# A change to a kernel

A Trainium2 kernel in raw Bass. Each change is traced through the code before it is run; then its result is given, and at the end why.

## The inputs

From the reference program:

~~~python
D_MODEL = 1024
BATCH = 1
SEQ = 512
DEPTH = 2
DEC_BATCH = 1
DEC_SEQ = 32
PAST_LEN = 256
CHUNK = 64
HEAD_DIM = 64
N_HEADS_A = 8
N_HEADS_B = 8
WIDTH_A = N_HEADS_A * HEAD_DIM
WIDTH_B = N_HEADS_B * HEAD_DIM
MIX_WIDTH = WIDTH_A + WIDTH_B
IDX_HEADS = 8
IDX_DIM = 64
TOPK_MAX = 256
Q_BLOCK = 128
N_BUCKETS = 32
T5_MAX_DISTANCE = 128
D_FF = 2816
CONV_WIDTH = 3
EPS = 1e-6
PROJ_SPLITS = (WIDTH_A, WIDTH_A, WIDTH_A, WIDTH_B, WIDTH_B, WIDTH_B, IDX_HEADS * IDX_DIM, IDX_DIM, IDX_HEADS)
PROJ_WIDTH = 3 * WIDTH_A + 3 * WIDTH_B + IDX_HEADS * IDX_DIM + IDX_DIM + IDX_HEADS
kernel_name = "hybrid_stickbreaking_dsa_convffn_step"
_drawn_inputs = setup_inputs
def setup_inputs(seed: int = 0) -> dict:
    key = jax.random.key(seed)
    ks = jax.random.split(key, 20)
    f32 = jnp.float32
    nrm = lambda k, shape, s=1.0: jax.random.normal(k, shape, f32) * s
    return {
        "x_prompt": nrm(ks[0], (BATCH, SEQ, D_MODEL)),
        "x_sample": nrm(ks[1], (DEC_BATCH, DEC_SEQ, D_MODEL)),
        "cache_a_k": nrm(ks[2], (DEPTH, DEC_BATCH, PAST_LEN, N_HEADS_A, HEAD_DIM)),
        "cache_a_v": nrm(ks[3], (DEPTH, DEC_BATCH, PAST_LEN, N_HEADS_A, HEAD_DIM)),
        "cache_b_k": nrm(ks[4], (DEPTH, DEC_BATCH, PAST_LEN, N_HEADS_B, HEAD_DIM)),
        "cache_b_v": nrm(ks[5], (DEPTH, DEC_BATCH, PAST_LEN, N_HEADS_B, HEAD_DIM)),
        "cache_idx_k": nrm(ks[6], (DEPTH, DEC_BATCH, PAST_LEN, IDX_DIM)),
        "state_ffn_conv": nrm(ks[7], (DEPTH, DEC_BATCH, CONV_WIDTH - 1, 2 * D_FF)),
        "rel_bias": nrm(ks[8], (N_BUCKETS, N_HEADS_B), 0.5),
        "norm1": 1.0 + nrm(ks[9], (DEPTH, D_MODEL), 0.01),
        "w_in": nrm(ks[10], (DEPTH, D_MODEL, PROJ_WIDTH), D_MODEL ** -0.5),
        "q_norm": 1.0 + nrm(ks[11], (DEPTH, HEAD_DIM), 0.01),
        "k_norm": 1.0 + nrm(ks[12], (DEPTH, HEAD_DIM), 0.01),
        "w_out": nrm(ks[13], (DEPTH, MIX_WIDTH, D_MODEL), MIX_WIDTH ** -0.5),
        "norm2": 1.0 + nrm(ks[14], (DEPTH, D_MODEL), 0.01),
        "w_up": nrm(ks[15], (DEPTH, D_MODEL, 2 * D_FF), D_MODEL ** -0.5),
        "conv_w": nrm(ks[16], (DEPTH, CONV_WIDTH, 2 * D_FF), CONV_WIDTH ** -0.5),
        "conv_b": nrm(ks[17], (DEPTH, 2 * D_FF), 0.01),
        "w_down": nrm(ks[18], (DEPTH, D_FF, D_MODEL), D_FF ** -0.5),
    }
def setup_inputs(seed=0):
    import zlib
    import numpy as np
    out = dict(_drawn_inputs(seed))
    spreads = {}
    factors = {'q_norm': 8.0, 'k_norm': 6.074, 'norm2': 3.924, 'conv_b': 4.445}
    for name, (base, spread) in spreads.items():
        noise = np.random.default_rng([zlib.crc32(name.encode()), seed]).standard_normal(out[name].shape)
        drawn = base * np.exp(spread * noise) if base else spread * noise
        out[name] = __import__('jax').numpy.asarray(drawn.astype(out[name].dtype))
    for name, factor in factors.items():
        out[name] = (out[name] * factor).astype(out[name].dtype)
    return out
~~~

## The kernel

This version passes the check below. Parts that the changes do not touch are left out, as marked.

~~~python
from contextlib import ExitStack
import math
import numpy as np
import concourse.bass as bass
from concourse import mybir
F32 = mybir.dt.float32
F32R = mybir.dt.float32r
BF16 = mybir.dt.bfloat16
ALU = mybir.AluOpType
ACT = mybir.ActivationFunctionType
P = 128
DM, SEQ, DEPTH, DEC, PAST = 1024, 512, 2, 32, 256
CHUNK, HD, NH, IDX_HEADS = 64, 64, 8, 8
DFF = 2816
EPS = 1e-6
N_BUCKETS, T5_MAX = 32, 128
TOK = SEQ + DEC
HALF = TOK // 2
KT = DM // P
PAIRS = NH // 2
QB = SEQ // P
KS = PAST + DEC
SKB = 3
TOPK_P = min(256, SEQ // 4)
TOPK_S = min(256, (PAST + DEC) // 4)
FT = DFF // P
PARTS = [8, 8, FT - 16]
UFT = 2 * FT
BIG = float(2.0 ** 100)
OUTSIDE = -3.0e38
TAKEN = -3.35e38
TAKEN_MAX = -3.2e38
LINE = 640
REL0 = 511
ZCAP = 40.0
COLS = [SEQ - c * P for c in range(QB)]
COFF = [sum(COLS[:c]) for c in range(QB)]
WOFF = [sum((b + 1) * P for b in range(c)) for c in range(QB + 1)]
def t5_bucket_of(rel):
    half, exact = N_BUCKETS // 2, N_BUCKETS // 4
    base = half if rel > 0 else 0
    n = abs(rel)
    if n < exact:
        return base + n
    large = exact + int(np.float32(np.log(np.float32(n / exact)) / np.float32(math.log(T5_MAX / exact)))
                        * np.float32(half - exact))
    return base + min(large, half - 1)
def constants():
    k, q = np.arange(P)[:, None], np.arange(P)[None, :]
    ident = (k == q)
    f = np.stack([ident, -(k >= q).astype(np.float32), -np.ones((P, P)), np.ones((P, P)),
                  (k // HD == q // HD), (k + q == P - 1)]).astype(np.float32)
    rep = (k % DEC == q % DEC) & (k < DEC)
    b = np.stack([ident, np.where(k >= q, -BIG, 0.0), rep]).astype(np.float32)
    hot = np.zeros((N_BUCKETS, LINE), np.float32)
    for r in range(LINE):
        hot[t5_bucket_of(r - REL0), r] = 1.0
    return f, b, hot
class Events:
    def __init__(self, sem, keys, by=1):
        self.sem = sem
        self.nth = {k: (i + 1) * by for i, k in enumerate(keys)}
        assert len(self.nth) == len(keys) and keys
        self.per_layer = len(keys) * by
    def at(self, layer, key, this_layer=True):
        return layer * self.per_layer + (self.per_layer * this_layer + self.nth[key])
    def last(self, layer, key):
        return layer * self.per_layer + self.nth[key]
def product(kind, i):
    return [("G", kind, i, 0), ("G", kind, i, 1)]
B_TILES = [(h, b) for h in range(NH) for b in range(QB)] + [("s", 0), ("s", 1)]
def a_phase():
    fill = [("aq", 1), ("ak", 1), ("aq", 2), ("ak", 2), ("aq", 3), ("ak", 3), ("bv", 0), ("bv", 1), ("bv", 2)]
    halves = [half for u in fill for half in product(*u)]
    turn = [("T", "ak", 0)]
    def take():
        half = halves.pop(0)
        if half[3] == 0:
            return [half]
        unit = half[1:3]
        if unit[0] in ("ak", "bv"):
            turn.append(("T", *unit))
        return [half, ("E", *unit)]
    def turned():
        return [turn.pop(0)] if turn else []
    s = []
    for h in range(NH - 2):
        s += [("AZ", h)] + take() + turned() + take() + [("AP", h), ("TOPK", 2), ("AS", h)]
        s += take() + [("AW", h), ("TOPK", 2)] + turned()
    assert not halves and not turn
    bq, bk, bv = product("bq", 0), product("bk", 0), product("bv", 3)
    s += [("AZ", 6), bq[0], bq[1], ("E", "bq", 0), ("S", "bq", 0), ("AP", 6), ("TOPK", 1), ("AS", 6)]
    s += [("N", "bq", 0), ("Y", "bq", 0), bk[0], ("AW", 6), ("AZ", 7), ("M", "bq", 0), bk[1], ("E", "bk", 0), ("S", "bk", 0)]
    s += [bv[0], ("AP", 7), ("TOPK", 1), ("AS", 7), ("N", "bk", 0), ("Y", "bk", 0), bv[1], ("AW", 7), ("M", "bk", 0)]
    s += [("ASZ",), ("E", "bv", 3), ("T", "bv", 3), ("T", "bk", 0), ("TOPK", 2), ("ASS",), ("TOPK", 99)]
    return s
def b_phase():
    extra = {i: [] for i in range(len(B_TILES) + 2)}
    late = {i: [] for i in range(len(B_TILES) + 2)}
    for p in range(1, PAIRS):
        i = 8 * (p - 1)
        halves = product("bq", p)
        extra[i] += [halves[0]]
        extra[i + 1] += [halves[1], ("E", "bq", p), ("S", "bq", p)]
        late[i + 2] += [("N", "bq", p)]
        halves = product("bk", p)
        extra[i + 3] += [halves[0], ("Y", "bq", p)]
        late[i + 3] += [("M", "bq", p)]
        extra[i + 4] += [halves[1], ("E", "bk", p), ("S", "bk", p)]
        late[i + 5] += [("N", "bk", p)]
        extra[i + 6] += [("Y", "bk", p)]
        late[i + 6] += [("M", "bk", p)]
        late[i + 7] += [("T", "bk", p)]
    n = len(B_TILES)
    for j in range(KT // 2):
        extra[25 + j] += [("O", j)]
    extra[n - 1] += [("G", "wo", 0, 0)]
    extra[n] += [("G", "wo", 1, 0)]
    s = []
    for i in range(n + 2):
        if i <= n:
            s += [("BL", i)]
        s += extra[i]
        if i >= 3 and B_TILES[i - 3][1] == QB - 1:
            s += [("BV", B_TILES[i - 3][0])]
        if i >= 2:
            s += [("BT", i - 2)]
        if i < n:
            s += [("BX", i)]
        s += late[i]
    s += [("BV", "s")]
    return s
def schedule():
    s = [("par",), ("kc", "a"), ("kc", "b"), ("kci",)]
    s += [("X", 1, j) for j in range(KT)]
    s += product("ik", 0) + [("R", 1, j) for j in range(KT)] + [("Y", "R", 1), ("M", "R", 1), ("E", "ik", 0)]
    s += product("iq", 0) + [("E", "iq", 0), ("T", "ik", 0)]
    for p in range(1, PAIRS):
        s += product("iq", p) + [("IDX", p - 1), ("E", "iq", p)]
    pend = [("IDX", PAIRS - 1)]
    for p in range(PAIRS):
        s += product("av", p) + pend + [("E", "av", p)]
        pend = [("T", "av", p)]
    s += product("aq", 0) + pend + [("E", "aq", 0), ("TOPK", 3)] + product("ak", 0) + [("E", "ak", 0), ("TOPK", 1)]
    s += a_phase()
    s += b_phase()
    s += [("O", j) for j in range(KT // 2, KT)]
    s += [("G", "wo", 0, 1), ("E", "wo", 0), ("X", 2, 0), ("G", "wo", 1, 1), ("E", "wo", 1), ("X", 2, 1)]
    for m in range(2, KT):
        halves = product("wo", m)
        s += [halves[0], ("R", 2, m - 2), halves[1], ("E", "wo", m), ("X", 2, m)]
    f = 0
    for part, n in enumerate(PARTS):
        for j in range(n):
            s += product("ua", f + j)
            if f + j == 0:
                s += [("R", 2, KT - 2), ("R", 2, KT - 1), ("Y", "R", 2), ("M", "R", 2)]
            s += [("E", "ua", f + j)] + product("ug", f + j) + [("E", "ug", f + j), ("F", f + j)]
        for m in range(KT):
            s += product("wd", part * KT + m) + [("E", "wd", part * KT + m)]
        f += n
    s += [("tail",)]
    out, n = [("L", 0), ("L", 1), ("C", 0), ("L", 2), ("C", 1), ("L", 3)], 0
    units = [st[1:3] for st in s if st[0] == "G" and st[3] == 1]
    nu = len(units)
    for st in s:
# ... lines 167 to 176 left out
def ring_before(i, n, slots, total=None):
    if i >= slots:
        return True, i - slots
    return False, max(j for j in range(n) if j % slots == i % slots)
def trunk(nc, io, out):
    units, steps = schedule()
    NU = len(units)
    unit_no = {u: n for n, u in enumerate(units)}
    RAW, SPLIT = 2, 2
# ... lines 186 to 188 left out
    NG = len(uses)
    ctx = ExitStack()
    with ctx:
        def sb(name, shape, dt=F32):
            return ctx.enter_context(nc.sbuf_tensor(name, shape, dt))
        def sem(name):
            return ctx.enter_context(nc.semaphore(name))
# ... lines 196 to 198 left out
        with ExitStack() as early:
            def eb(name, shape, dt=F32):
                return early.enter_context(nc.sbuf_tensor(name, shape, dt))
# ... lines 202 to 205 left out
        with ExitStack() as pro:
            x_nat = pro.enter_context(nc.sbuf_tensor("x_nat", [P, QB, DM], F32))
            xs_nat = pro.enter_context(nc.sbuf_tensor("xs_nat", [DEC, DM], F32))
# ... lines 209 to 222 left out
        cache = sb("cache", [P, 2, NH * HD])
        excl = sb("excl", [P, WOFF[QB]], BF16)
        excl_s = sb("excl_s", [DEC, KS], BF16)
        cf = sb("cf", [P, 6, P])
        cb = sb("cb", [P, 3, P], BF16)
        ident, neg_tri, neg_ones, ones, head_ones, anti = (cf[:, i, :] for i in range(6))
        ident_b, causal_b, rep_b = (cb[:, i, :] for i in range(3))
        work = sb("work", [P, WOFF[QB]])
        wts = sb("wts", [P, WOFF[QB]])
        prob = sb("prob", [P, 2, SEQ])
        rstd = sb("rstd", [P, TOK])
        va = sb("va", [P, TOK])
        vb = sb("vb", [P, TOK])
        sq = sb("sq", [P, 2, TOK])
        nraw = sb("nraw", [P, TOK])
        rows = sb("rows", [P, QB, P])
        rows_s = sb("rows_s", [DEC, P])
        iw_nat = sb("iw_nat", [P, QB + 1, IDX_HEADS])
        gains = sb("gains", [P, 2, KT])
        qk_gain = sb("qk_gain", [P, 2])
        par = sb("par", [P, 6, UFT])
        top8 = sb("top8", [P, 8])
        stat = sb("stat", [P, 4, 4])
        tails = sb("tails", [P, 4, UFT])
        tail_nat = rows[0:UFT]
        one_c = sb("one_c", [P, 1])
        cb_f32 = work[:, LINE:LINE + 3 * P].rearrange("p (a c) -> p a c", a=3)
        U = TOK + 4
        ubuf = {"ua": work[:, 0:U], "ug": work[:, U:2 * U]}
        cbuf = {"ua": wts[:, 0:U - 2], "ug": wts[:, U:2 * U - 2]}
        g_ps = [ctx.enter_context(nc.psum_tensor(f"g_ps{i}", [P, 2, 512], F32)) for i in range(2)]
        a_ps = [ctx.enter_context(nc.psum_tensor(f"a_ps{i}", [P, 512], F32)) for i in range(4)]
        def gslot(key):
            return g_ps[use_no[key] % 2]
        line_dram = nc.dram_tensor("bias_line", (NH, LINE), F32, kind="Internal").ap()
        def ev(name, keys, by=1):
            return Events(sem(name), keys, by)
# ... lines 260 to 262 left out
        g_full = ev("g_full", ends)
        g_free = [ev(f"g_free{i}", [u for n, u in enumerate(uses) if n % 2 == i]) for i in range(2)]
        par_in = ev("par_in", ["p"], 16 * 7)
        cache_in = {k: ev("cache_in_" + k, ["k"], 32 if k == "i" else 16) for k in "abi"}
# ... lines 267 to 269 left out
        xg_done = ev("xg_done", [("X", i, j) for i in (1, 2) for j in range(KT)])
        norms = [("R", 1)] + [(k, 0) for k in ("bq", "bk")] + [(k, p) for p in range(1, PAIRS) for k in ("bq", "bk")] + [("R", 2)]
        sq_done = ev("sq_done", [st for st in steps if st[0] in ("R", "S")])
        r_full = ev("r_full", [("R", 1, j) for j in range(KT)] + [("R", 2, j) for j in range(KT)])
# ... lines 274 to 276 left out
        e_done = ev("e_done", [st for st in steps if st[0] == "E"])
        t_done = ev("t_done", [st for st in steps if st[0] == "T"])
        rows_out = ev("rows_out", [("ik",)] + [(n, p) for n in ("ak", "bk") for p in range(PAIRS)], 32)
        v_out = ev("v_out", ["a", "b"], 48)
        ikdup = ev("ikdup", ["i"], 32)
        kc_done = ev("kc_done", ["a", "b", "i"])
        IB = QB + 1
        itiles = [(p, e, b) for p in range(PAIRS) for e in range(2) for b in range(1, IB)]
        def score_of(b):
            if b == QB:
                return score[0:DEC, WOFF[QB] - P:]
            return score[:, WOFF[b] - P:WOFF[b + 1] - P]
        i_full = ev("i_full", itiles)
        i_relu = ev("i_relu", itiles)
        i_add = ev("i_add", itiles)
        tk_done = ev("tk_done", [1, 2, 3, "s"])
        heads = list(range(NH))
        az_full = ev("az_full", heads + ["s"])
        a_min = ev("a_min", [(h, j) for h in heads for j in range(3)] + [("s", 0), ("s", 1)])
        a_ln = ev("a_ln", [(h, j) for h in heads for j in range(3)] + [("s", 0), ("s", 1)])
        a_sp = ev("a_sp", [(h, j) for h in heads for j in range(3)] + [("s", 0), ("s", 1)])
        as_full = ev("as_full", heads + ["s"])
        a_w = ev("a_w", heads + ["s"])
        o_full = ev("o_full", [("a", h) for h in heads] + [("a", "s")] + [("b", h) for h in heads] + [("b", "s")])
        o_out = ev("o_out", [("a", h) for h in heads] + [("a", "s")] + [("b", h) for h in heads] + [("b", "s")])
        btiles = B_TILES
        bl_full = ev("bl_full", btiles)
        b_max = ev("b_max", btiles)
        b_exp = ev("b_exp", btiles)
        b_rcp = ev("b_rcp", btiles)
        b_nrm = ev("b_nrm", btiles)
# ... lines 308 to 332 left out
        def gview(key, parts=P):
            return gslot(key)[0:parts, :, 0:HALF]
        def halves(ap):
            return ap.rearrange("p (a b) -> p a b", a=2)
        def unit_shape(n):
            kind, i = units[n]
            if kind == "ik":
                return KT, HD + IDX_HEADS
            if kind == "wd":
                return PARTS[i // KT], P
            return KT, P
        def unit_source(l, n):
# ... lines 345 to 355 left out
            else:
                W = NH * HD
# ... lines 358 to 363 left out
        def q_slot(kind, p):
            return q_use.index((kind, p)) % 2
        def k_slot(kind, p):
            return k_use.index((kind, p)) % 2
        def rows_source(kind, p):
            if kind in ("av", "bv"):
                return (nraw, vb)[p % 2][:]
            return k_t[:, k_slot(kind, p), :]
        def z_view(c):
            bank, off = [(0, 0), (1, 0), (2, 0), (1, COLS[1])][c]
            return a_ps[bank][:, off:off + COLS[c]]
        def w_view(t, c):
            off = [0, 512, 1024, 512 + COLS[1]][c]
            return t[:, off:off + COLS[c]]
        ZB = [(0, 512), (512, 512), (1024, 256)]
        def par_in_wait(eng, l):
            eng.wait_ge(par_in.sem, par_in.at(l, "p"))
            eng.sem_inc(spacer, 1)
        def prob_f(j):
            return prob[:].rearrange("p a b -> p (a b)")[:, 0:TOK] if j % 2 == 0 else nraw[:]
        sq_keys = list(sq_done.nth)
        def before_sq(act, l, key):
            i = sq_keys.index(key)
            prev = sq_keys[i - 2]
            if prev[0] == "R":
                act.wait_ge(r_full.sem, r_full.at(l, prev, i >= 2))
            else:
                act.wait_ge(g_full.sem, g_full.at(l, ("N", *prev[1:]), i >= 2))
        def sq_slot(key):
            return sq[:, sq_keys.index(key) % 2, :]
        def freed(eng, key):
            eng.sem_inc(g_free[use_no[key] % 2].sem, 1)
        def g_free_now(eng, l, key):
            eng.wait_ge(g_free[use_no[key] % 2].sem, g_free[use_no[key] % 2].at(l, key))
        def g_free_before(eng, l, key):
            eng.wait_ge(g_free[use_no[key] % 2].sem, g_free[use_no[key] % 2].last(l, key))
        row_keys = list(rows_out.nth)
        def prev_rows(eng, l, kind, p):
            i = row_keys.index((kind, p) if kind != "ik" else ("ik",))
            if i:
                eng.wait_ge(rows_out.sem, rows_out.at(l, row_keys[i - 1]))
            else:
                eng.wait_ge(tail_out.sem, tail_out.last(l, "t"))
        def idx_shape(b):
            return (b * P, (b + 1) * P, P) if b < QB else (SEQ, KS, DEC)
        def b_width(t):
            return KS if t[0] == "s" else (t[1] + 1) * P
        o_keys = list(o_full.nth)
        def o_high(j):
            return act_lo[:, (j + KT // 2) % KT, :]
        def f_place(f):
            part = 0
            while f >= PARTS[part]:
                f -= PARTS[part]
                part += 1
            return part, f
        def v_product(pe, l, w, h):
            p = h // 2
            if h == 0:
                pe.wait_ge(t_done.sem, t_done.at(l, ("T", w + "v", PAIRS - 1)))
            key = o_keys[o_keys.index((w, h)) - 1]
            if o_keys.index((w, h)):
                pe.wait_ge(o_out.sem, o_out.at(l, key))
            for c in range(QB):
                mm = pe.matmul(a_ps[3][:, c * P:SEQ], v_nat[:, c, p * P:(p + 1) * P], w_view(wts, c), start=(c == 0), stop=(c == QB - 1), skip_group_check=True)
            mm.then_inc(o_full.sem, 1)
        def user_done(eng, l, kind, p, now=True):
            def w(e, key):
                eng.wait_ge(e.sem, e.at(l, key, now))
            if kind == "iq":
                w(i_full, (p, 1, QB))
            elif kind in ("aq", "ak"):
                w(az_full, 2 * p + 1)
                if kind == "ak":
                    w(g_full, ("T", kind, p))
            elif kind in ("bq", "bk"):
                w(bl_full, (2 * p + 1, QB - 1))
                if kind == "bk":
                    w(g_full, ("T", kind, p))
            else:
                w(g_full, ("T", kind, p))
        def q_free(eng, l, kind, p):
            same, m = ring_before(q_use.index((kind, p)), len(q_use), 2)
            user_done(eng, l, *q_use[m], now=same)
        def k_free(eng, l, kind, p):
            same, m = ring_before(k_use.index((kind, p)), len(k_use), 2)
            user_done(eng, l, *k_use[m], now=same)
        def topk_rounds(dve, l):
            jobs = [(b, P, score_of(b), excl[:, WOFF[b]:WOFF[b + 1]], TOPK_P) for b in range(1, QB)]
            jobs.append(("s", DEC, score_of(QB), excl_s[:], TOPK_S))
            for b, n, s, ex, top in jobs:
                if b == 1:
                    dve.wait_ge(bl_full.sem, bl_full.last(l, ("s", 1)))
                if b != "s":
                    dve.memset(s[0:CHUNK, b * P + CHUNK:(b + 1) * P], OUTSIDE)
                    dve.drain()
                for _ in range(top // 8):
                    dve.max(top8[0:n, :], s)
                    dve.drain()
                    dve.match_replace(s, top8[0:n, :], s, TAKEN)
                    dve.drain()
                    yield True
                dve.tensor_scalar(ex, s, TAKEN_MAX, -BIG, ALU.is_gt, ALU.mult)
                dve.drain()
                dve.sem_inc(tk_done.sem, 1)
        def o_evac(dve, l, w, h):
            dve.wait_ge(o_full.sem, o_full.at(l, (w, h)))
            if (w, h) == ("a", 0):
                dve.wait_ge(g_full.sem, g_full.last(l, ("G", "wd", 3 * KT - 1)))
            t0 = 0 if w == "a" else PAIRS
            if h == "s":
                for e in range(2):
                    r = slice(e * HD, (e + 1) * HD)
                    src = a_ps[3][r, 0:PAIRS * 64].rearrange("p (t e q) -> p t e q", t=PAIRS, e=2)[:, :, e, :]
                    dve.tensor_copy(o_t[r, t0:t0 + PAIRS, SEQ:TOK], src)
            else:
                r = slice((h % 2) * HD, (h % 2 + 1) * HD)
                dve.tensor_copy(o_t[r, t0 + h // 2, 0:SEQ], a_ps[3][r, :])
            dve.drain()
            dve.sem_inc(o_out.sem, 1)
        block = ctx.enter_context(nc.Block())
        @block.sync
        def _(sp):
# ... lines 487 to 505 left out
            with sp.Fori(0, DEPTH) as l:
                for st in steps:
# ... lines 508 to 515 left out
                    elif k == "par":
                        sp.wait_ge(g_full.sem, g_full.last(l, ("G", "wd", 3 * KT - 1)))
                        sp.sem_inc(spacer, 1)
                        sp.wait_ge(g_full.sem, g_full.last(l, ("tail",)))
                        sp.sem_inc(spacer, 1)
                        for i in range(3):
# ... lines 522 to 526 left out
                    elif k in ("kc", "kci"):
# ... lines 528 to 532 left out
                        else:
                            sp.wait_ge(g_full.sem, g_full.last(l, ("kci",)))
                            sp.sem_inc(spacer, 1)
                        if w == "i":
# ... lines 537 to 539 left out
                        else:
                            src = io["cache_a_k" if w == "a" else "cache_b_k"][l][0].rearrange("(t p) h d -> p t (h d)", p=P)
                            sp.dma_start(cache[:], src).then_inc(cache_in[w].sem, 16)
                            sp.wait_ge(o_out.sem, o_out.last(l, (w, "s")))
                            sp.sem_inc(spacer, 1)
                            src = io["cache_a_v" if w == "a" else "cache_b_v"][l][0].rearrange("(t p) h d -> p t (h d)", p=P)
# ... lines 546 to 581 left out
        def _(act):
# ... lines 583 to 589 left out
            with act.Fori(0, DEPTH) as l:
                act.preload_act_table_set("natural_log_exp_and_others")
                for st in steps:
# ... lines 593 to 600 left out
                    elif k == "X":
# ... lines 602 to 604 left out
                        if which == 1:
                            act.wait_ge(x_new.sem, x_new.last(l, ("wd", 2 * KT + j)))
                        else:
                            act.wait_ge(x_new.sem, x_new.at(l, ("wo", j)))
                        if which == 1:
                            act.wait_ge(g_full.sem, g_full.last(l, ("G", "ug", FT - 1)))
                        else:
                            act.wait_ge(g_full.sem, g_full.at(l, ("G", "bk", PAIRS - 1)))
                        if j >= 2:
                            act.wait_ge(x_split.sem, x_split.at(l, ("X", which, j - 2)))
                        elif which == 2:
                            act.wait_ge(x_split.sem, x_split.at(l, ("X", 1, KT - 2 + j)))
                        else:
                            act.wait_ge(x_split.sem, x_split.last(l, ("X", 2, KT - 2 + j)))
                        act.activation(prob_f(j), x_t[:, j, :], ACT.Copy, scale=gains[:, which - 1, j:j + 1])
                        act.drain()
# ... lines 621 to 625 left out
                        act.wait_ge(e_done.sem, e_done.at(l, ("E", st[1], st[2])))
                        before_sq(act, l, st)
                        act.activation(sq_slot(st), nraw[:], ACT.Square).then_inc(sq_done.sem, 1)
                    elif k == "Y":
                        act.wait_ge(v_done.sem, v_done.at(l, st[1:]))
                        if st[1] == "bq" and st[2] < 2:
                            act.wait_ge(g_full.sem, g_full.at(l, ("T", "bv", (1, 3)[st[2]])))
                        act.activation(vb[:], va[:], ACT.Ln)
                        act.drain()
                        act.activation(vb[:], vb[:], ACT.Exp, scale=-0.5).then_inc(y_done.sem, 1)
                    elif k == "T":
# ... lines 637 to 639 left out
                        if kind in ("av", "bv"):
                            cols = slice(p * P, (p + 1) * P)
                            if p == 0 and kind == "av":
                                act.wait_ge(g_full.sem, g_full.last(l, ("G", "wd", 3 * KT - 1)))
                                act.wait_ge(v_out.sem, v_out.last(l, "b"))
                            if kind == "bv":
                                act.wait_ge(o_full.sem, o_full.at(l, ("a", 2 * p + 1)))
                                act.wait_ge(v_out.sem, v_out.at(l, "a"))
                            act.activation(v_nat[:, :, cols], g[:, 0, :].rearrange("p (t c) -> p t c", t=QB), ACT.Copy)
                            if p == 0:
                                act.wait_ge(o_full.sem, o_full.last(l, (kind[0], "s")))
                            ins = act.activation(vs_nat[kind[0]][0:DEC, 2, cols], g[0:DEC, 1, 0:P], ACT.Copy)
                            act.drain()
# ... lines 653 to 667 left out
                    elif k == "IDX":
                        for e in range(2):
                            for b in range(1, IB):
                                key = (st[1], e, b)
                                i = itiles.index(key)
                                n, w, nq = idx_shape(b)
                                act.wait_ge(i_full.sem, i_full.at(l, key))
                                act.wait_ge(i_add.sem, i_add.at(l, itiles[i - 2], i >= 2))
                                act.activation(prob[0:nq, i % 2, 0:w], a_ps[i % 4][0:nq, 0:w], ACT.Relu).then_inc(i_relu.sem, 1)
                    elif k == "AZ":
                        h = st[1]
                        for j, (o, w) in enumerate(ZB):
                            act.wait_ge(a_min.sem, a_min.at(l, (h, j)))
                            act.activation(work[:, o:o + w], work[:, o:o + w], ACT.Exp)
                            act.drain()
                            act.activation(work[:, o:o + w], work[:, o:o + w], ACT.Ln, bias=one_c[:, 0:1]).then_inc(a_ln.sem, 1)
                    elif k == "AW":
                        h = st[1]
                        act.wait_ge(as_full.sem, as_full.at(l, h))
                        act.wait_ge(o_full.sem, o_full.at(l, ("a", h - 1) if h else ("b", "s"), h > 0))
                        if h == 0:
                            act.wait_ge(a_prod.sem, a_prod.last(l, FT - 1))
                        for j, (o, w) in enumerate(ZB):
                            ins = act.activation(wts[:, o:o + w], a_ps[j][:, 0:w], ACT.Exp)
                        ins.then_inc(a_w.sem, 1)
                    elif k == "ASZ":
                        for j, (r, o, w) in enumerate(((P, 0, 512), (DEC, 512, 256))):
                            act.wait_ge(a_min.sem, a_min.at(l, ("s", j)))
                            act.activation(work[0:r, o:o + w], work[0:r, o:o + w], ACT.Exp)
                            act.drain()
                            act.activation(work[0:r, o:o + w], work[0:r, o:o + w], ACT.Ln, bias=one_c[0:r, 0:1]).then_inc(a_ln.sem, 1)
                    elif k == "ASS":
                        act.wait_ge(as_full.sem, as_full.at(l, "s"))
                        act.wait_ge(o_full.sem, o_full.at(l, ("a", NH - 1)))
# ... lines 702 to 724 left out
                    elif k == "O":
                        j = st[1]
                        act.wait_ge(o_out.sem, o_out.at(l, ("a" if j < PAIRS else "b", "s")))
                        if j == 0:
                            act.wait_ge(tk_done.sem, tk_done.at(l, "s"))
                        if j == PAIRS:
                            act.wait_ge(v_out.sem, v_out.at(l, "b"))
# ... lines 732 to 765 left out
        def _(pe):
# ... lines 767 to 779 left out
            for i, (b, w) in enumerate(bias_tiles):
                if i >= 4:
                    pe.wait_ge(pro_turned, i - 3)
                pe.matmul(a_ps[i % 4][:, 0:w], anti, b, start=True, stop=True).then_inc(pro_turn, 1)
            pe.wait_ge(pro_turned, len(bias_tiles))
            for s in (g_full, i_full, az_full, as_full, o_full, bl_full, bt_full, r_full):
                pe.sem_inc(s.sem, s.per_layer)
            with pe.Fori(0, DEPTH) as l:
                for st in steps:
# ... lines 789 to 840 left out
                    elif k == "R":
                        _, which, j = st
                        if j == 0 and which == 1:
                            pe.wait_ge(v_done.sem, v_done.last(l, ("R", 2)))
                        if j == 0 and which == 2:
                            pe.wait_ge(b_exp.sem, b_exp.at(l, btiles[-1]))
# ... lines 847 to 856 left out
                    elif k == "T":
                        kind, p = st[1], st[2]
                        if kind == "bk":
                            pe.wait_ge(r_done.sem, r_done.at(l, ("bk", p)))
                            pe.sem_inc(spacer, 1)
                        else:
                            pe.wait_ge(e_done.sem, e_done.at(l, ("E", kind, p)))
# ... lines 864 to 870 left out
                        pe.wait_ge(e_done.sem, e_done.at(l, ("E", "ug", FT - 1)))
# ... lines 872 to 875 left out
                    elif k == "IDX":
                        p = st[1]
                        pe.wait_ge(e_done.sem, e_done.at(l, ("E", "iq", p)))
                        if p == 0:
                            pe.wait_ge(ikdup.sem, l * ikdup.per_layer + 2 * ikdup.per_layer)
                            pe.wait_ge(kc_done.sem, kc_done.at(l, "i"))
                            pe.wait_ge(o_out.sem, o_out.last(l, ("b", "s")))
                            pe.wait_ge(v_done.sem, v_done.at(l, ("R", 1)))
                        for e in range(2):
                            for b in range(1, IB):
# ... lines 886 to 890 left out
                                keys = ik_t[:, 0:w] if b < QB else iks_t[:, 0:w]
                                pe.matmul(a_ps[i % 4][0:nq, 0:w], q_pad[:, q_slot("iq", p), e, q0:q0 + nq], keys, start=True, stop=True).then_inc(i_full.sem, 1)
                    elif k == "AZ":
                        h = st[1]
                        p, e = divmod(h, 2)
                        pe.wait_ge(e_done.sem, e_done.at(l, ("E", "ak", p)))
                        if h == 0:
                            pe.wait_ge(i_relu.sem, i_relu.at(l, itiles[-1]))
# ... lines 899 to 918 left out
                    elif k in ("ASZ", "ASS"):
# ... lines 920 to 932 left out
                        else:
# ... lines 934 to 937 left out
                            pe.matmul(zs[0], neg_ones[0:DEC, :], sps[2], start=False, stop=False, skip_group_check=True)
                            pe.matmul(zs[1], neg_tri, sps[1], start=False, stop=False, skip_group_check=True)
                            pe.matmul(zs[1], neg_ones[0:DEC, :], sps[2], start=False, stop=True, skip_group_check=True)
                            pe.matmul(zs[2], neg_tri[0:DEC, 0:DEC], sps[2], start=False, stop=True, skip_group_check=True).then_inc(as_full.sem, 1)
                            pe.wait_ge(a_w.sem, a_w.at(l, "s"))
                            pe.wait_ge(o_out.sem, o_out.at(l, ("a", NH - 1)))
                            for p in range(PAIRS):
                                for kb in range(SKB):
                                    r, o = (P, kb * 256) if kb < 2 else (DEC, 512)
                                    mm = pe.matmul(a_ps[3][:, p * 64:(p + 1) * 64], vs_nat["a"][0:r, kb, p * P:(p + 1) * P], wts[0:r, o + p * 64:o + (p + 1) * 64],
                                                   start=(kb == 0), stop=(kb == SKB - 1))
                            mm.then_inc(o_full.sem, 1)
                    elif k == "BL" and st[1] < len(btiles):
                        i = st[1]
                        t = btiles[i]
                        h, b = t
                        w = b_width(t)
                        z = a_ps[i % 2][:, 0:w]
                        if i == 0:
                            pe.wait_ge(a_w.sem, a_w.at(l, "s"))
                        if i >= 2:
                            pe.wait_ge(b_exp.sem, b_exp.at(l, btiles[i - 2]))
                        if h == 0 and b:
                            pe.wait_ge(tk_done.sem, tk_done.at(l, b))
                        if h == "s":
                            if b == 0:
                                pe.wait_ge(kc_done.sem, kc_done.at(l, "b"))
                            for r in range(2):
                                p = 2 * b + r
                                pe.matmul(z[r * 64:(r + 1) * 64, :], q_smp[:, p, :, :], ks_t["b"][:, p, :], start=True, stop=False, skip_group_check=True)
                            pe.matmul(z, rep_b[0:DEC, :], excl_s[:], start=False, stop=True, skip_group_check=True).then_inc(bl_full.sem, 1)
                        else:
                            p, e = divmod(h, 2)
                            if b == 0 and e == 0:
                                pe.wait_ge(r_done.sem, r_done.at(l, ("bk", p)))
                            pe.matmul(z, q_pad[:, q_slot("bq", p), e, b * P:(b + 1) * P], k_t[:, k_slot("bk", p), 0:w], start=True, stop=False)
                            pe.matmul(z, ident_b, excl[:, WOFF[b]:WOFF[b] + w], start=False, stop=True).then_inc(bl_full.sem, 1)
                    elif k == "BT":
                        i = st[1]
                        pe.wait_ge(b_nrm.sem, b_nrm.at(l, btiles[i]))
                        if i:
                            pe.wait_ge(bt_out.sem, bt_out.at(l, btiles[i - 1]))
                        w = b_width(btiles[i])
# ... lines 981 to 1010 left out
        def _(dve):
# ... lines 1012 to 1032 left out
            with dve.Fori(0, DEPTH) as l:
                topk = topk_rounds(dve, l)
                for st in steps:
# ... lines 1036 to 1043 left out
                    elif k == "kc":
                        dve.wait_ge(g_full.sem, g_full.at(l, st))
                        dve.wait_ge(o_full.sem, o_full.last(l, (st[1], "s")))
                        g = gslot(st)
                        for a in range(2):
# ... lines 1049 to 1052 left out
                    elif k == "kci":
                        dve.wait_ge(g_full.sem, g_full.at(l, st))
                        dve.wait_ge(i_full.sem, i_full.last(l, itiles[-1]))
                        dve.tensor_copy(iks_t[:, 0:PAST], gslot(st)[:, 0, 0:PAST])
                        dve.drain()
# ... lines 1058 to 1087 left out
                                    dve.scalar_tensor_tensor(q_pad[r, q_slot("bq", p), e, :], nraw[r, :], qk_gain[r, 0:1], vb[r, :], ALU.mult, ALU.mult)
# ... lines 1089 to 1094 left out
                                        dve.tensor_copy(q_smp[r, pair, e, :], q_pad[r, q_slot("bq", pair), e, SEQ:TOK])
                            else:
                                k_free(dve, l, "bk", p)
                                dve.scalar_tensor_tensor(k_t[:, k_slot("bk", p), :], nraw[:], qk_gain[:, 1:2], vb[:], ALU.mult, ALU.mult)
# ... lines 1099 to 1102 left out
                    elif k == "E":
# ... lines 1104 to 1106 left out
                        if kind in ("iq", "aq"):
# ... lines 1108 to 1111 left out
                            if kind == "aq":
                                dve.drain()
                                if p == 0:
                                    dve.wait_ge(o_full.sem, o_full.last(l, ("b", "s")))
                                for e in range(2):
                                    r = slice(e * HD, (e + 1) * HD)
                                    dve.tensor_copy(q_smp[r, p, e, :], q_pad[r, q_slot(kind, p), e, SEQ:TOK])
                        elif kind in ("ik", "av", "bv", "ak"):
# ... lines 1120 to 1122 left out
                                dve.wait_ge(g_full.sem, g_full.at(l, ("T", kind, p - 2)))
                            elif kind == "av":
                                dve.wait_ge(x_split.sem, x_split.at(l, ("X", 1, KT - 1)))
                            else:
                                dve.wait_ge(g_full.sem, g_full.at(l, ("T", "av", PAIRS - 2 + p)))
                            c = HD + IDX_HEADS if kind == "ik" else P
                            dst = rows_source(kind, p)[0:c]
                            dve.tensor_tensor(halves(dst), gview(("G", kind, p), c), halves(rstd[0:c, :]), ALU.mult)
                            dve.drain()
                            if kind == "ik":
                                dve.wait_ge(i_full.sem, i_full.last(l, itiles[-1]))
                                dve.wait_ge(kc_done.sem, kc_done.at(l, "i"))
                                dve.tensor_copy(ik_t[0:HD, :], dst[0:HD, :])
# ... lines 1136 to 1138 left out
                        elif kind in ("bq", "bk"):
                            if (kind, p) == ("bq", 0):
                                dve.wait_ge(g_full.sem, g_full.at(l, ("T", "bv", 2)))
                            else:
                                dve.wait_ge(sq_done.sem, sq_done.at(l, sq_keys[sq_keys.index(("S", kind, p)) - 1]))
# ... lines 1144 to 1187 left out
                    elif k == "IDX":
                        for e in range(2):
                            for b in range(1, IB):
# ... lines 1191 to 1195 left out
                                if h == 0 and b == 1:
                                    dve.wait_ge(t_done.sem, t_done.at(l, ("T", "ik", 0)))
                                    dve.wait_ge(g_full.sem, g_full.last(l, ("G", "wd", 3 * KT - 1)))
                                dst = score_of(b)
                                if h == 0:
# ... lines 1201 to 1209 left out
                    elif k == "AZ":
# ... lines 1211 to 1214 left out
                        else:
                            dve.wait_ge(c_done.sem, c_done.last(l, ("ug", FT - 1)))
                        for j, (o, w) in enumerate(ZB):
                            dve.tensor_scalar(work[:, o:o + w], a_ps[j][:, 0:w], ZCAP, None, ALU.min).then_inc(a_min.sem, 1)
                    elif k == "AP":
                        h = st[1]
                        for j, (o, w) in enumerate(ZB):
                            dve.wait_ge(a_ln.sem, a_ln.at(l, (h, j)))
                            dve.tensor_tensor(work[:, o:o + w], work[:, o:o + w], a_ps[j][:, 0:w], ALU.max).then_inc(a_sp.sem, 1)
                    elif k == "ASZ":
                        dve.wait_ge(az_full.sem, az_full.at(l, "s"))
# ... lines 1226 to 1229 left out
                        for j, (r, o, w, z) in enumerate(views):
                            dve.wait_ge(a_ln.sem, a_ln.at(l, ("s", j)))
                            dve.tensor_tensor(work[0:r, o:o + w], work[0:r, o:o + w], z[0:r, 0:w], ALU.max).then_inc(a_sp.sem, 1)
                    elif k == "ASS":
                        o_evac(dve, l, "a", "s")
                    elif k == "AW":
                        o_evac(dve, l, "a", st[1])
                    elif k == "BL":
                        i = st[1]
                        if i < len(btiles):
                            t = btiles[i]
                            w = b_width(t)
                            dve.wait_ge(bl_full.sem, bl_full.at(l, t))
                            if i >= 4:
                                dve.wait_ge(b_nrm.sem, b_nrm.at(l, btiles[i - 4]))
                                dve.sem_inc(spacer, 1)
                            else:
                                dve.wait_ge(b_nrm.sem, b_nrm.last(l, btiles[i - 4]))
                                dve.sem_inc(spacer, 1)
                            bias = bias_s[:, t[1], :] if t[0] == "s" else strip[:, t[0], SEQ - w:SEQ]
                            dve.tensor_tensor_reduce(a_ps[i % 2][:, 0:w], a_ps[i % 2][:, 0:w], bias, 1.0, TAKEN, ALU.add, ALU.max, stat[:, i % 4, 0:1])
                            dve.drain()
                            dve.tensor_scalar(stat[:, i % 4, 1:2], stat[:, i % 4, 0:1], -1.0, None, ALU.mult).then_inc(b_max.sem, 1)
                        if i:
                            dve.wait_ge(b_exp.sem, b_exp.at(l, btiles[i - 1]))
# ... lines 1255 to 1268 left out
        def _(pool):
            for s in (lo_done, x_split, b_nrm):
                pool.sem_inc(s.sem, s.per_layer)
            with pool.Fori(0, DEPTH) as l:
                for st in steps:
# ... lines 1274 to 1284 left out
                    elif k == "BL" and st[1]:
# ... lines 1286 to 1288 left out
                        pool.sem_inc(spacer, 1)
                        pool.tensor_scalar(prob[:, i % 2, 0:w], prob[:, i % 2, 0:w], stat[:, i % 4, 3:4], 1.0, ALU.mult, ALU.mult).then_inc(b_nrm.sem, 1)
_OUT = [("y_p", (1, SEQ, DM)), ("y_s", (1, DEC, DM)),
        ("p_ak", (DEPTH, 1, SEQ, NH, HD)), ("p_av", (DEPTH, 1, SEQ, NH, HD)),
# ... lines 1293 to 1297 left out
def kernel(**inputs):
# ... lines 1299 to 1309 left out
    for name, a in data.items():
        arrays["in_" + name] = a
        io[name] = nc.dram_tensor("in_" + name, a.shape, mybir.dt.from_np(a.dtype), kind="ExternalInput").ap()
    out = {}
    for name, shape in _OUT:
        ap = nc.dram_tensor("out_" + name, shape, F32, kind="ExternalOutput").ap()
# ... lines 1316 to 1326 left out
~~~

## The check

Each version is built for the chip and then run in the instruction-level simulator with its race detector on. The run must end, and the outputs must be finite and agree with the reference within bounds. A version can fail by a data race, a semaphore race, a deadlock, NaN or inf, wrong values, a read of memory that it has not written, or a refusal by the build. The simulator fills memory that was never written with NaN and refuses most reads of bytes that still belong to an earlier tile.

## Change 1, to the kernel above

~~~diff
--- before.py
+++ after.py
@@ -73,26 +73,31 @@
     fill = [("aq", 1), ("ak", 1), ("aq", 2), ("ak", 2), ("aq", 3), ("ak", 3), ("bv", 0), ("bv", 1), ("bv", 2)]
     halves = [half for u in fill for half in product(*u)]
     turn = [("T", "ak", 0)]
+    leave = []
     def take():
         half = halves.pop(0)
-        if half[3] == 0:
-            return [half]
-        unit = half[1:3]
-        if unit[0] in ("ak", "bv"):
-            turn.append(("T", *unit))
-        return [half, ("E", *unit)]
+        if half[3] == 1:
+            leave.append(("E", *half[1:3]))
+            if half[1] in ("ak", "bv"):
+                turn.append(("T", *half[1:3]))
+        return [half]
+    def left():
+        return [leave.pop(0)] if leave else []
     def turned():
-        return [turn.pop(0)] if turn else []
+        return [turn.pop(0)] if turn and not leave else []
     s = []
     for h in range(NH - 2):
-        s += [("AZ", h)] + take() + turned() + take() + [("AP", h), ("TOPK", 2), ("AS", h)]
-        s += take() + [("AW", h), ("TOPK", 2)] + turned()
-    assert not halves and not turn
+        s += [("AZ", h)] + take() + turned() + take() + [("AP", h)] + left() + [("TOPK", 1), ("AS", h), ("AX", h)]
+        s += take() + [("AW", h)] + left() + turned()
+        if h % 2:
+            s += [("TOPK", 1)]
+    assert not halves and not leave
+    s += turn
     bq, bk, bv = product("bq", 0), product("bk", 0), product("bv", 3)
-    s += [("AZ", 6), bq[0], bq[1], ("E", "bq", 0), ("S", "bq", 0), ("AP", 6), ("TOPK", 1), ("AS", 6)]
-    s += [("N", "bq", 0), ("Y", "bq", 0), bk[0], ("AW", 6), ("AZ", 7), ("M", "bq", 0), bk[1], ("E", "bk", 0), ("S", "bk", 0)]
-    s += [bv[0], ("AP", 7), ("TOPK", 1), ("AS", 7), ("N", "bk", 0), ("Y", "bk", 0), bv[1], ("AW", 7), ("M", "bk", 0)]
-    s += [("ASZ",), ("E", "bv", 3), ("T", "bv", 3), ("T", "bk", 0), ("TOPK", 2), ("ASS",), ("TOPK", 99)]
+    s += [("AZ", 6), bq[0], bq[1], ("AP", 6), ("E", "bq", 0), ("S", "bq", 0), ("AS", 6), ("AX", 6)]
+    s += [("N", "bq", 0), ("Y", "bq", 0), bk[0], ("AW", 6), ("AZ", 7), ("M", "bq", 0), bk[1], bv[0], ("AP", 7), ("E", "bk", 0), ("S", "bk", 0)]
+    s += [("AS", 7), ("AX", 7), ("N", "bk", 0), ("Y", "bk", 0), bv[1], ("AW", 7), ("M", "bk", 0)]
+    s += [("ASZ",), ("E", "bv", 3), ("T", "bv", 3), ("T", "bk", 0), ("TOPK", 1), ("ASS",)]
     return s
 def b_phase():
     extra = {i: [] for i in range(len(B_TILES) + 2)}
@@ -110,8 +115,10 @@
         late[i + 5] += [("N", "bk", p)]
         extra[i + 6] += [("Y", "bk", p)]
         late[i + 6] += [("M", "bk", p)]
-        late[i + 7] += [("T", "bk", p)]
+        late[i + 8] += [("T", "bk", p)]
     n = len(B_TILES)
+    for i in range(9):
+        late[2 * i + 1] += [("TOPK", 1)]
     for j in range(KT // 2):
         extra[25 + j] += [("O", j)]
     extra[n - 1] += [("G", "wo", 0, 0)]
@@ -139,9 +146,9 @@
         s += product("iq", p) + [("IDX", p - 1), ("E", "iq", p)]
     pend = [("IDX", PAIRS - 1)]
     for p in range(PAIRS):
-        s += product("av", p) + pend + [("E", "av", p)]
+        s += product("av", p) + pend + [("E", "av", p)] + ([("TOPK", 1)] if p else [])
         pend = [("T", "av", p)]
-    s += product("aq", 0) + pend + [("E", "aq", 0), ("TOPK", 3)] + product("ak", 0) + [("E", "ak", 0), ("TOPK", 1)]
+    s += product("aq", 0) + pend + [("E", "aq", 0), ("TOPK", 2)] + product("ak", 0) + [("E", "ak", 0)]
     s += a_phase()
     s += b_phase()
     s += [("O", j) for j in range(KT // 2, KT)]
@@ -241,7 +248,7 @@
         gains = sb("gains", [P, 2, KT])
         qk_gain = sb("qk_gain", [P, 2])
         par = sb("par", [P, 6, UFT])
-        top8 = sb("top8", [P, 8])
+        top8 = sb("top8", [P, QB - 1, 8])
         stat = sb("stat", [P, 4, 4])
         tails = sb("tails", [P, 4, UFT])
         tail_nat = rows[0:UFT]
@@ -289,7 +296,7 @@
         i_full = ev("i_full", itiles)
         i_relu = ev("i_relu", itiles)
         i_add = ev("i_add", itiles)
-        tk_done = ev("tk_done", [1, 2, 3, "s"])
+        tk_done = ev("tk_done", ["p", "s"])
         heads = list(range(NH))
         az_full = ev("az_full", heads + ["s"])
         a_min = ev("a_min", [(h, j) for h in heads for j in range(3)] + [("s", 0), ("s", 1)])
@@ -449,23 +456,27 @@
             same, m = ring_before(k_use.index((kind, p)), len(k_use), 2)
             user_done(eng, l, *k_use[m], now=same)
         def topk_rounds(dve, l):
-            jobs = [(b, P, score_of(b), excl[:, WOFF[b]:WOFF[b + 1]], TOPK_P) for b in range(1, QB)]
-            jobs.append(("s", DEC, score_of(QB), excl_s[:], TOPK_S))
-            for b, n, s, ex, top in jobs:
-                if b == 1:
-                    dve.wait_ge(bl_full.sem, bl_full.last(l, ("s", 1)))
-                if b != "s":
-                    dve.memset(s[0:CHUNK, b * P + CHUNK:(b + 1) * P], OUTSIDE)
+            prompt = [(P, score_of(b), excl[:, WOFF[b]:WOFF[b + 1]]) for b in range(1, QB)]
+            sample = [(DEC, score_of(QB), excl_s[:])]
+            dve.wait_ge(bl_full.sem, bl_full.last(l, ("s", 1)))
+            for b in range(1, QB):
+                dve.memset(score_of(b)[0:CHUNK, b * P + CHUNK:(b + 1) * P], OUTSIDE)
+            dve.drain()
+            for jobs, top in ((prompt, TOPK_P), (sample, TOPK_S)):
+                for turn in range(top // 8):
+                    for i, (n, s, _) in enumerate(jobs):
+                        dve.max(top8[0:n, i, :], s)
                     dve.drain()
-                for _ in range(top // 8):
-                    dve.max(top8[0:n, :], s)
+                    for i, (n, s, _) in enumerate(jobs):
+                        dve.match_replace(s, top8[0:n, i, :], s, TAKEN)
                     dve.drain()
-                    dve.match_replace(s, top8[0:n, :], s, TAKEN)
-                    dve.drain()
-                    yield True
-                dve.tensor_scalar(ex, s, TAKEN_MAX, -BIG, ALU.is_gt, ALU.mult)
+                    if turn < top // 8 - 1:
+                        yield True
+                for n, s, ex in jobs:
+                    dve.tensor_scalar(ex, s, TAKEN_MAX, -BIG, ALU.is_gt, ALU.mult)
                 dve.drain()
                 dve.sem_inc(tk_done.sem, 1)
+                yield True
         def o_evac(dve, l, w, h):
             dve.wait_ge(o_full.sem, o_full.at(l, (w, h)))
             if (w, h) == ("a", 0):
@@ -681,7 +692,7 @@
                             act.activation(work[:, o:o + w], work[:, o:o + w], ACT.Exp)
                             act.drain()
                             act.activation(work[:, o:o + w], work[:, o:o + w], ACT.Ln, bias=one_c[:, 0:1]).then_inc(a_ln.sem, 1)
-                    elif k == "AW":
+                    elif k == "AX":
                         h = st[1]
                         act.wait_ge(as_full.sem, as_full.at(l, h))
                         act.wait_ge(o_full.sem, o_full.at(l, ("a", h - 1) if h else ("b", "s"), h > 0))
@@ -957,11 +968,12 @@
                             pe.wait_ge(a_w.sem, a_w.at(l, "s"))
                         if i >= 2:
                             pe.wait_ge(b_exp.sem, b_exp.at(l, btiles[i - 2]))
-                        if h == 0 and b:
-                            pe.wait_ge(tk_done.sem, tk_done.at(l, b))
+                        if t == (0, 1):
+                            pe.wait_ge(tk_done.sem, tk_done.at(l, "p"))
                         if h == "s":
                             if b == 0:
                                 pe.wait_ge(kc_done.sem, kc_done.at(l, "b"))
+                                pe.wait_ge(tk_done.sem, tk_done.at(l, "s"))
                             for r in range(2):
                                 p = 2 * b + r
                                 pe.matmul(z[r * 64:(r + 1) * 64, :], q_smp[:, p, :, :], ks_t["b"][:, p, :], start=True, stop=False, skip_group_check=True)
~~~

### Trace

1. The diff, hunk by hunk.
 - `a_phase`: E steps move to a `leave` list. TOPK counts fall, ACT's step `AX` is added, heads 6 and 7 are reordered, and the closing `("TOPK", 99)` goes.
 - `b_phase`: `("T", "bk", p)` moves one tile later, and `("TOPK", 1)` is put at `late[1], late[3], ..., late[17]`.
 - `schedule`: TOPK 1 after E av 1, 2 and 3; TOPK 2 instead of 3 after E aq 0; none after E ak 0.
 - `top8` grows from [P, 8] to [P, 3, 8].
 - `tk_done` keys become "p" and "s" (2 per layer, formerly 4).
 - `topk_rounds`: three prompt blocks per round, then the sample; different yields.
 - ACT's `AW` branch becomes `AX`.
 - PE `BL`: tile (0, 1) waits for "p"; tile ("s", 0) waits for "s".

2. Does the new `a_phase` pass its own assert? `halves` holds 9 × 2 = 18 entries and six heads take three each, so it empties.
 - Head 0: aq1 h0, T ak0, aq1 h1, AP, E aq1, then ak1 h0.
 - Head 1: ak1 h1 leaves E ak1 pending, so `turned()` gives nothing; aq2 h0, AP, E ak1, aq2 h1, AW, E aq2, T ak1.
 - Head 5: bv1 h1, bv2 h0, AP, E bv1, bv2 h1, AW, E bv2, T bv1.
 `leave` is empty and `turn` holds T bv2, which `s += turn` adds. Every T follows its E. The assert holds.

3. Do the delayed E steps strand a `g_ps` slot? At head 1, ak1 is complete and aq2 h0 starts before E ak1. There are two slots (`use_no[key] % 2`), and the preceding aq1 and T ak0 were evacuated at head 0. At head 7, bk0 is complete and bv3 h0 starts before E bk0, while N bk0 comes after E bk0. No more than two open uses are seen. The construction of `uses` is left out, so the exact slot numbers cannot be written down, but the listed order shows no use needing a third slot.

4. `AX` on ACT: it waits for `as_full` of h, issued by PE at `("AS", h)` just before, and `o_full` of h-1, issued at PE's earlier AW. Its `a_w` increment feeds PE at AW h, which follows. DVE and PE still match `"AW"` for their own parts. The forward order is acyclic here.

5. The rounds: `dve.max(top8[0:n, i, :], s)` for three i, a drain, three `match_replace`, a drain. Each block has its own eight-column slice of `top8`, and the next round's `max` comes after a drain. The sample reuses slice 0 after `dve.drain()`. Reads follow writes with drains between, so this closes. Growth is 64 bytes per partition; the SBUF total cannot be formed from the printed lines.

6. How many generator calls does "p" need? `TOPK_P = min(256, 512 // 4)` = 128, so 16 turns. `if turn < top // 8 - 1: yield True` yields after turns 0 to 14, which are 15 yields. Turn 15 runs on without a yield into `tensor_scalar`, the drain and `dve.sem_inc(tk_done.sem, 1)`, then yields. The increment for "p" is therefore issued in the 16th call. `TOPK_S = min(256, 288 // 4)` = 72 gives 9 turns, so "s" is issued in call 16 + 9 = 25.

7. How many calls precede the first wait? The TOPK handler of DVE is among the lines left out; the old `("TOPK", 99)` over 57 rounds fits a handler that makes up to that many `next` calls with a default.
 - E av 1, 2, 3: 1 each, 3 in all.
 - after E aq 0: 2, making 5.
 - heads 0 to 5, after AP: 1 each, making 11.
 - heads 1, 3, 5, `if h % 2`: 1 each, making 14.
 - heads 6 and 7: none.
 - before `("ASS",)`: 1, making 15.
 So 15 calls come before `b_phase`, one short of 16. DVE has then finished turn 14 and turn 15 is still unissued.

8. Where does the 16th call sit? In `b_phase` each trip adds BL i, extra, BV, BT, BX, then `late[i]`. Trip 0 has no TOPK (`late[2 * i + 1]` starts at 1). Trip 1 is BL 1, extra[1] (bq 1 h1, E, S), BX 1, then `late[1]` with the 16th call. So the call comes after BL 1 in DVE's own stream.

9. What do PE and DVE do at BL 1? Tile 1 of `B_TILES` is (0, 1). PE: `if t == (0, 1): pe.wait_ge(tk_done.sem, tk_done.at(l, "p"))`. In layer 0 that value is 0 × 2 + 2 + 1 = 3. Only then does it issue the two matmuls, the second with `.then_inc(bl_full.sem, 1)`. DVE at BL 1: `dve.wait_ge(bl_full.sem, bl_full.at(l, t))` for the same t = (0, 1).

10. Could something else satisfy the threshold of 3? One initial layer of 2 is what `at` with `this_layer` presumes, and the only printed layer increments of `tk_done` are the two in the generator. The one for "p" is in call 16. DVE stands at `bl_full` for (0, 1) and cannot reach `late[1]`; PE stands at `tk_done` and cannot issue the matmul that would raise `bl_full`. Each engine works its stream in order (the Trainium skill's architecture page gives each engine its own instruction stream and joins them only by semaphores), so the cycle cannot open. Extra or delayed ACT work changes nothing.

11. Does the old code close the same point? There `("TOPK", 99)` at the end of `a_phase` ran every remaining round before `b_phase`, so all four `tk_done` increments preceded BL 1. The diff removes that flush.

12. The sample count shows the same shortage: 15 + 9 = 24 calls in all against 25 needed. The "s" increment is never emitted, so PE's wait at ("s", 0) and ACT's wait at `("O", 0)` would also have no producer. This is met later than step 9's cycle.

13. The remaining change: T bk p at `late[8p]` instead of `late[8p - 1]`. For p = 1 that is trip 8, after bq 2 h0 and before bq 2 h1 in trip 9. Its source slot of `k_t` is next overwritten at M bk for p + 2, which waits through `k_free` on `g_full` of `("T", kind, p)`. This closes.

14. Weighing: the cycle between PE's `tk_done` wait and DVE's `bl_full` wait at tile (0, 1) in layer 0 is certain on every schedule if one TOPK unit is one round, which the counts (9 sample rounds against 9 TOPK steps) bear out. The missing "s" increment ranks second. No race or shape fault was found ahead of it. The forecast is a deadlock; the hidden TOPK handler is the one remaining doubt.

Verdict before the run: it deadlocks (chance of passing: 7 in 100).

### Result

The version deadlocked.

~~~text
DeadlockException: Deadlock detected!
simulate(): machine quiescent with 41 timeline(s) still parked — deadlock:
  core 0 I-11846: parked on SemWait { wait: SyncWait { sync_type: semaphore, id: 139, ant_name: Some("bl_full"), wait_mode: sem_ge_reg, wait_value: None, wait_reg: Some("DVE_tmp_11842") }, receive_overhead_ns: 11 }
  core 0 I-14130: parked on SemWait { wait: SyncWait { sync_type: semaphore, id: 142, ant_name: Some("b_rcp"), wait_mode: sem_ge_reg, wait_value: None, wait_reg: Some("Pool_tmp_14127") }, receive_overhead_ns: 8 }
  core 0 I-2214: parked on SemWait { wait: SyncWait { sync_type: semaphore, id: 104, ant_name: Some("g_full"), wait_mode: sem_ge_reg, wait_value: None, wait_reg: Some("Activation_tmp_2211") }, receive_overhead_ns: 8 }
  core 0 I-545: parked on SemWait { wait: SyncWait { sync_type: semaphore, id: 103, ant_name: Some("lo_done"), wait_mode: sem_ge_reg, wait_value: None, wait_reg: Some("SP_tmp_542") }, receive_overhead_ns: 0 }
  core 0 I-5785: parked on SemWait { wait: SyncWait { sync_type: semaphore, id: 130, ant_name: Some("tk_done"), wait_mode: sem_ge_reg, wait_value: None, wait_reg: Some("PE_tmp_5782") }, receive_overhead_ns: 29 }
[cut]
~~~

## Why change 1 failed

Another version passed the same check. Against the failing version:

~~~diff
--- before.py
+++ after.py
@@ -94,7 +94,7 @@
     assert not halves and not leave
     s += turn
     bq, bk, bv = product("bq", 0), product("bk", 0), product("bv", 3)
-    s += [("AZ", 6), bq[0], bq[1], ("AP", 6), ("E", "bq", 0), ("S", "bq", 0), ("AS", 6), ("AX", 6)]
+    s += [("AZ", 6), bq[0], bq[1], ("AP", 6), ("E", "bq", 0), ("S", "bq", 0), ("AS", 6), ("AX", 6), ("TOPK", 1)]
     s += [("N", "bq", 0), ("Y", "bq", 0), bk[0], ("AW", 6), ("AZ", 7), ("M", "bq", 0), bk[1], bv[0], ("AP", 7), ("E", "bk", 0), ("S", "bk", 0)]
     s += [("AS", 7), ("AX", 7), ("N", "bk", 0), ("Y", "bk", 0), bv[1], ("AW", 7), ("M", "bk", 0)]
     s += [("ASZ",), ("E", "bv", 3), ("T", "bv", 3), ("T", "bk", 0), ("TOPK", 1), ("ASS",)]
~~~

The change removes `("TOPK", 99)`, which in the passing kernel ran all remaining rounds before `b_phase`. With the new generator, "p" needs 128 // 8 = 16 calls, since `dve.sem_inc(tk_done.sem, 1)` follows the 16th turn. Before `b_phase` the schedule makes 3 + 2 + 6 + 3 + 1 = 15. The 16th is `late[1]`, after BL 1.

At BL 1, PE runs `pe.wait_ge(tk_done.sem, tk_done.at(l, "p"))` before the matmul that raises `bl_full` for (0, 1). DVE waits for that `bl_full` before it can reach `late[1]`. The message shows both: PE's I-5785 on `tk_done` and DVE's I-11846 on `bl_full`. It does not name the tile; (0, 1) in layer 0 is likely. Pool's `b_rcp` wait is likely downstream.

The one repair line adds `("TOPK", 1)` after `("AX", 6)`. The 16th call is then the one before `("ASS",)`, ahead of `b_phase`, and the nine later calls complete "s". This cures the count. The second shortage the trace named, 24 calls against 25, is gone too.

The rule is from the code: an increment must be issued ahead of any wait on its own queue that depends on it. A chip would hang too (not run); the Trainium skill's page on debugging hangs lists unsatisfiable semaphore waits as a cause.

The trace in hindsight. The forecast was right, by the real cause. Steps 6 to 9 decided it: 16 calls needed, 15 made before `b_phase`, and the 16th behind BL 1 in DVE's stream. Recounting gives the same 15, 16, 24 and 25, and the threshold 0 × 2 + 2 + 1 = 3.

Step 7 guessed that one TOPK unit is one `next` call, the handler being left out; the result and the one-call repair fit that reading. Step 3 rested on the left-out list of `uses`, and step 13 on the left-out slot list `k_use`; the other version keeps both orders and passes in the simulator. Step 12's shortage was never reached in this run.

To carry over. When a flush of a Python generator is replaced by counted calls spread over a schedule, count the calls up to each semaphore increment, and check that the call that issues it comes before the same engine's first wait that depends on it.
